# A change to a kernel

A Trainium2 kernel in raw Bass. Each change is traced through the code before it is run; then its result is given, and at the end why.

## The inputs

From the reference program:

~~~python
D_MODEL = 1024
BATCH = 1
SEQ = 256
DEPTH = 2
N_BRANCH = 4
BRANCH_W = 256
GM_GROUPS = 4
GM_CHUNK = 128
GM_GD = BRANCH_W // GM_GROUPS
POOL_WINDOWS = (2, 4, 8, 16)
POOL_GD = BRANCH_W // len(POOL_WINDOWS)
ATT_HEADS = 4
ATT_HD = BRANCH_W // ATT_HEADS
IDX_HEADS = 4
IDX_HD = 32
TOPK_MAX = 256
Q_BLOCK = 128
REL_BUCKETS = 32
REL_MAX_DIST = 128
CONV_K = 31
D_FF = 2816
EPS = 1e-6
IN_SIZES = (2 * BRANCH_W, BRANCH_W, BRANCH_W, BRANCH_W, BRANCH_W, IDX_HEADS * IDX_HD, IDX_HD, IDX_HEADS, 2 * BRANCH_W, N_BRANCH * D_MODEL)
IN_COLS = 2 * BRANCH_W + 4 * BRANCH_W + IDX_HEADS * IDX_HD + IDX_HD + IDX_HEADS + 2 * BRANCH_W + N_BRANCH * D_MODEL
HEAD_DIM = 64
ROPE_DIM = HEAD_DIM // 4
ROPE_THETA = 500000.0
NEG_INF = -1e30
RMS_EPS = 1e-6
NSA_HEADS = 4
NSA_CMP_LEN = 32
NSA_CMP_STRIDE = 16
NSA_CMP_HIDDEN = 128
NSA_SEL_LEN = 64
NSA_SEL_TOPK = 16
NSA_WINDOW = 512
NSA_FORCE_SCORE = 1e4
DIL_PATTERNS = ((128, 1), (512, 4), (2048, 16))
DIL_HEADS_PER_GROUP = 2
def setup_inputs(seed=0):
    out = dict(first_inputs(seed))
    for name, value in second_inputs(seed + 1).items():
        if name != "x":
            out[name + "_2"] = value
    return out
def setup_inputs(seed=0):
    import zlib
    import numpy as np
    out = dict(_drawn_inputs(seed))
    spreads = {}
    factors = {'gm_v_g': 3.156,
     'conv_b': 2.726,
     'conv_ln_b': 4.887,
     'ada_b_2': 5.201,
     'norm_g_2': 6.042,
     'nsa_cmp_pe_2': 8.0,
     'nsa_cmp_w1_2': 2.702,
     'fox_f_bias_2': 3.029}
    for name, (base, spread) in spreads.items():
        noise = np.random.default_rng([zlib.crc32(name.encode()), seed]).standard_normal(out[name].shape)
        drawn = base * np.exp(spread * noise) if base else spread * noise
        out[name] = jnp.asarray(drawn.astype(out[name].dtype))
    for name, factor in factors.items():
        out[name] = (out[name] * factor).astype(out[name].dtype)
    return out
~~~

## The kernel

This version passes the check below. Parts that the changes do not touch are left out, as marked.

~~~python
from contextlib import ExitStack
import numpy as np
import concourse.bass as bass
from concourse import mybir
F32 = mybir.dt.float32
F32R = mybir.dt.float32r
ALU = mybir.AluOpType
ACT = mybir.ActivationFunctionType
AX = mybir.AxisListType
P = 128
D = 1024
C = D // P
T = 256
# ... lines 14 to 46 left out
ROPED = [0, 1, 3, 4, 5]
CHUNK2 = {"w0": 0, "w1": 1, "d2": 2, "f0": 3, "f1": 4, "f2": 5}
SIDE1 = {2: ["gm0"], 3: ["gm1"], 4: ["pool0"], 5: ["pool1"], 7: ["idx 0"], 8: ["idx 1"], 9: ["convh"],
         **{10 + j: [f"top {j}", f"tap {j}"] for j in range(8)},
         18: ["qk 0"], 19: ["ln1"], 20: ["tr 0", "qk 1"], 21: ["ln2"], 22: ["pv 0", "tr 1"], 23: ["pv 1", "ln3"]}
class Counts:
    def __init__(self, known=None):
        self.known, self.order, self.section, self.layer, self.newest = known, {}, "setup", 0, {}
    def done(self, who, what):
        names = self.order.setdefault((who, self.section), {})
        assert what not in names, what
        names[what] = len(names) + 1
        self.newest[who] = what
        return 1
    def at(self, who, what, section=None):
        if self.known is None:
            return 1
        section = section or self.section
        value = self.known[(who, section)][what]
        for s, times in (("setup", 1), ("block1", DEPTH), ("block2", DEPTH), ("end", 1)):
            if s == section:
                break
            value += times * len(self.known.get((who, s), {}))
        if section == self.section and section.startswith("block"):
            return value + self.layer * len(self.known[(who, section)])
        return value + ((DEPTH - 1) * len(self.known[(who, section)]) if section.startswith("block") else 0)
def spread(ap, at, n):
    dims = [list(d) for d in ap.ap]
    dims.insert(at, [0, n])
    return bass.AP(ap.tensor, ap.offset, dims)
def window(ap, dims):
    return bass.AP(ap.tensor, ap.offset, [list(ap.ap[0])] + [list(d) for d in dims])
def program(nc, known, i, out):
    m = Counts(known)
    at, done = m.at, m.done
    with ExitStack() as ctx:
        def sb(name, shape, dt=F32):
            return ctx.enter_context(nc.sbuf_tensor(name, shape, dt))
# ... lines 85 to 90 stand in the diff
        NH = sb("NH", [P, C, T], F32R)
        NL = sb("NL", [P, C, T], F32R)
        T8 = sb("T8", [P, C, T])
        BH = sb("BH", [P, 8, T], F32R)
        BL = sb("BL", [P, 8, T], F32R)
        arena = sb("arena", [P, 21700])
        used = {"shared": 0, "block1": 0, "block2": 0}
        def place(where, *shape):
            size = int(np.prod(shape))
            a = used[where] + (used["shared"] if where != "shared" else 0)
            used[where] += size
            assert used["shared"] + max(used["block1"], used["block2"]) <= 21700
            v = arena[:, a:a + size]
            if len(shape) == 2:
                v = v.rearrange("p (a b) -> p a b", b=shape[1])
            if len(shape) == 3:
                v = v.rearrange("p (a b c) -> p a b c", b=shape[1], c=shape[2])
            return v
        ident = place("shared", P)
        tri = place("shared", T)
        causal = place("shared", CAUSAL)
        mean_d = place("shared", P)
        mean_w = place("shared", P)
        eps = place("shared", 1)
        rms = place("shared", 3, T)
        vrow = place("shared", P)
        vec = place("shared", P)
        vec0 = place("shared", 16)
        cond = place("shared", C)
        mods = place("shared", DEPTH, 72)
        modl = place("shared", 72)
        gains = place("shared", 48)
        acc_ada = place("shared", 2 * T)
        PT = place("shared", 2, CAUSAL)
        NM = place("shared", 10, 4)
        DEN = place("shared", 10, 4)
        FAC = place("shared", 10, 4)
        G = place("block1", 32, T)
# ... lines 129 to 154 left out
        QT, KT, VT, VG = (T8[:, 2 * k:2 * k + 2, :] for k in range(4))
        ADA = ((0, ADA_V), (ADA_V, 2 * T - ADA_V))
        ADW = [G[:, 8:24, :].rearrange("p c t -> p (c t)")[:, C * o:C * (o + w)].rearrange("p (c n) -> p c n", n=w) for o, w in ADA]
# ... lines 158 to 179 left out
        PTC = T8[:, 0:4, :]
        FM = T8[:, 4:7, :].rearrange("p a t -> p (a t)").rearrange("p (e k) -> p e k", e=2)
# ... lines 182 to 200 left out
        Z = T8[:, 0:4, :].rearrange("p (r a) t -> p r a t", r=2)
        RT = T8[:, 4:8, :].rearrange("p (r a) t -> p r a t", r=2)
# ... lines 203 to 205 left out
        ps = ctx.enter_context(nc.psum_tensor("ps", [P, 8, 512], F32))
# ... lines 207 to 224 left out
        stored = sem("stored")
        pe_done, act_done, dve_done, pool_done = sem("pe_done"), sem("act_done"), sem("dve_done"), sem("pool_done")
# ... lines 227 to 236 left out
        def _(sp):
# ... lines 238 to 242 left out
            def cols(slot, a, b, n):
                return raw[:, slot, 0:8 * n].rearrange("p (c n) -> p c n", n=n)[:, :, a:b]
# ... lines 245 to 248 left out
            def down(w, i):
                view = w.rearrange("(k p) n -> p k n", p=P)
                return [(lambda s: raw[:, s, 0:1024], view[:, 2 * i, :]),
                        (lambda s: raw[:, s, 1024:2048], view[:, 2 * i + 1, :])]
            def halves(w, a, n):
                view = w.rearrange("(c p) n -> p c n", p=P)
                return [(lambda s, h=h: raw[:, s, 0:8 * n].rearrange("p (c n) -> p c n", n=n)[:, 4 * h:4 * h + 4, :],
                         view[:, 4 * h:4 * h + 4, a:a + n]) for h in range(2)]
            def rows(w, k):
                view = w.rearrange("(k p) n -> p k n", p=P)
                return [(lambda s, j=j: raw[:, s, 1024 * j:1024 * j + 1024], view[:, k + j, :]) for j in range(2)]
# ... lines 260 to 267 left out
            sp.dma_start(T8[:, :, :].rearrange("p (a b) t -> p a (b t)", a=2),
                         i["x"][0].rearrange("(a p) d -> p a d", p=P)).then_inc(const_in, 16)
            for n, (dst, src) in enumerate([
                (ident, i["ident"]), (tri, i["tri"]), (causal, i["causal"]), (RC.rearrange("p a b -> p (a b)"), i["rcount"]),
# ... lines 272 to 283 left out
            for block in (1, 2):
                m.section = f"block{block}"
                with sp.Fori(0, DEPTH) as l:
# ... lines 287 to 289 left out
                    else:
                        gu1, dn1 = i["ffn_w_in_2"][l, 0], i["ffn_w_out_2"][l, 0]
                        gu2, dn2 = i["ffn_w_in_2"][l, 1], i["ffn_w_out_2"][l, 1]
                    ffn(block, l, 0, gu1, dn1)
                    for u in range(UNITS):
                        if block == 1:
                            if u < BR1:
                                pieces = halves(i["w_in"][l], *COLS1[u])
                            elif u < OUT1:
                                pieces = rows(i["w_branch"][l, u - BR1], 0)
                            else:
                                pieces = halves(i["w_out"][l], 256 * (u - OUT1), 256)
                        else:
                            if u in (W1_U, W1_U + 1):
                                pieces = [(lambda s, kv=kv: raw[64 * kv:64 * kv + 64, s, 0:2048].rearrange("p (j n) -> p j n", n=P),
                                           i["nsa_cmp_w1_2"][l, kv, 1024 * (u - W1_U):1024 * (u - W1_U) + 1024, :]
                                           .rearrange("(j d) n -> d j n", d=64)) for kv in range(2)]
                            elif u < BR2:
                                parts = COLS2[u]
                                if len(parts) == 1:
                                    pieces = halves(i["mix_w_in_2"][l], *parts[0])
                                else:
                                    n = parts[0][1] + parts[1][1]
                                    view = i["mix_w_in_2"][l].rearrange("(c p) n -> p c n", p=P)
                                    pieces = []
                                    for k, (a, w) in enumerate(parts):
                                        o = 0 if k == 0 else parts[0][1]
                                        pieces.append((lambda s, o=o, w=w, n=n: cols(s, o, o + w, n), view[:, :, a:a + w]))
                            elif u == BR2:
                                pieces = rows(i["br_w_nsa_2"][l], 0)
                            elif u == BR2 + 1:
                                pieces = rows(i["br_w_fox_2"][l], 0)
                            elif u == BR2 + 2:
                                pieces = [(lambda s: raw[:, s, 0:1024], i["br_w_fox_2"][l, 256:384, :]),
                                          (lambda s: raw[:, s, 1024:2048], i["br_w_dil_2"][l])]
                            else:
                                pieces = halves(i["mix_w_out_2"][l], 256 * (u - OUT2), 256)
                        load(block, l, 11 + u // 3, u % 3, pieces)
# ... lines 328 to 334 stand in the diff
            m.section = "setup"
            nc.gpsimd.memset(eps, EPS).then_inc(pool_done, done("pool", "eps"))
            nc.gpsimd.memset(mean_d, 1.0 / D).then_inc(pool_done, done("pool", "mean_d"))
            nc.gpsimd.memset(mean_w, 1.0 / 256).then_inc(pool_done, done("pool", "mean_w"))
            def small(dst, src):
                pool.dma_start(dst, src).then_inc(small_in, 16)
            def take_wait(k):
                nc.gpsimd.tensor_tensor(pool_tick[:, k:k + 1], eps, eps, ALU.mult)
            def load_rows(block, l):
                def rows(dst, src):
                    pool.dma_start(dst, src).then_inc(rows_in, 16)
                if block == 1:
                    for name, row, n in (("ffn1_pre_g", V1_PRE1, 8), ("ffn1_post_g", V1_POST1, 8), ("mix_pre_g", V1_PREM, 8),
                                         ("mix_post_g", V1_POSTM, 8), ("ffn2_pre_g", V1_PRE2, 8), ("ffn2_post_g", V1_POST2, 8),
                                         ("pool_scale", V1_PS, 2), ("conv_b", V1_CB, 2), ("conv_ln_g", V1_LG, 2), ("conv_ln_b", V1_LB, 2)):
                        rows(vrow[row:row + n], i[name][l].rearrange("(c p) -> c p", p=P))
                    rows(vrow[V1_DW:V1_N], i["conv_dw"][l].rearrange("j (c p) -> (j c) p", p=P))
                else:
                    rows(vrow[V2_G:V2_B], i["norm_g_2"][l].rearrange("k (c p) -> (k c) p", p=P))
                    rows(vrow[V2_B:V2_PE], i["ada_b_2"][l].rearrange("(k p) -> k p", p=P))
                    rows(vrow[V2_PE:V2_N].rearrange("p (v d) -> p v d", v=2), i["nsa_cmp_pe_2"][l].rearrange("v j d -> j v d"))
            def ada(l, s):
                w = i["ada_w_2"][l].rearrange("(c p) n -> p c n", p=P)
                with pool.Fori(0, 9) as k:
                    a = 18 * l + 9 * s + k
                    for h, (o, n) in reversed(list(enumerate(ADA))):
                        pool.wait_ge(ada_sum[h], a + 1)
                        pool.dma_start(ADW[h], w[:, :, bass.ds(512 * (9 * s + k) + o, n)]).then_inc(ada_in[h], 16)
                    pool.wait_ge(ada_in[1], 16 * (a + 1))
                    nc.gpsimd.tensor_tensor(ADW[1], ADW[1], spread(cond, 2, ADA[1][1]), ALU.mult).then_inc(ada_fold, 1)
                    for n, half in enumerate((4, 2)):
                        pool.wait_ge(ada_fold, 3 * a + n + 1)
                        nc.gpsimd.tensor_tensor(ADW[1][:, 0:half], ADW[1][:, 0:half], ADW[1][:, half:2 * half], ALU.add).then_inc(ada_fold, 1)
                    pool.wait_ge(ada_fold, 3 * a + 3)
                    pool.wait_ge(ada_out, a + 1)
                    nc.gpsimd.tensor_tensor(acc_ada[:, ADA_V:], ADW[1][:, 0], ADW[1][:, 1], ALU.add).then_inc(ada_sum[1], 1)
            def update(name, x):
                h, pair = HG[:, 6:8, :], XT[:, 6:8, :]
# ... lines 373 to 387 left out
            for block in (1, 2):
# ... lines 389 to 398 left out
                with pool.Fori(0, DEPTH) as l:
# ... lines 400 to 422 left out
                    for u in range(UNITS):
# ... lines 424 to 444 left out
                        if block == 1 and u in (BR1 + 1, BR1 + 2):
                            k = u - BR1
                            for b in range(4):
# ... lines 448 to 451 left out
                                nc.gpsimd.tensor_tensor(T8[:, pair, :], (G if k == 1 else T8)[:, pair, :], G[:, 8 * k + 2 * b:8 * k + 2 * b + 2, :],
                                                        ALU.add).then_inc(pool_done, done("pool", f"sum {k} {b}"))
                        if block == 2 and u == BR2 + 2:
                            for b in range(4):
                                pair = slice(2 * b, 2 * b + 2)
                                pool.wait_ge(dve_done, at("dve", "gated 1" if b == 3 else f"gated 1 {b}"))
                                nc.gpsimd.tensor_tensor(T8[:, pair, :], G2[:, pair, :], G2[:, 16 + 2 * b:18 + 2 * b, :],
# ... lines 459 to 466 left out
        def split_pieces(block, pos, s, dst):
            u = pos - UNITS
            if block == 1 and u == IDX_U:
                a, b = dst[:, s, 0:8 * 260].rearrange("p (c n) -> p c n", n=260), raw[:, s, 0:8 * 164].rearrange("p (c n) -> p c n", n=164)
# ... lines 471 to 478 left out
            return [(dst[:, s, 0:n], raw[:, s, 0:n])]
        @block_.scalar
        def _(act):
            def split_hi(block, l, q, s, pos=0):
# ... lines 483 to 485 left out
                for dst, src in split_pieces(block, pos, s, hi):
                    last = nc.scalar.activation(dst, src, ACT.Copy)
# ... lines 488 to 495 left out
            def squares(name, x, block):
                for b in UPDATES[block]:
# ... lines 498 to 501 left out
                    nc.scalar.activation(T8[:, 2 * b:2 * b + 2, :], XT[:, 2 * b:2 * b + 2, :], ACT.Square)\
                        .then_inc(act_done, done("act", f"{name} sq{b}"))
                root(name, 3)
            def pre(name, shift):
                for c in range(C):
                    act.wait_ge(dve_done, at("dve", f"{name} n{c}"))
                    if shift is None:
                        ins = nc.scalar.activation(NH[:, c, :], T8[:, c, :], ACT.Copy)
                    else:
                        ins = nc.scalar.activation(NH[:, c, :], T8[:, c, :], ACT.Identity, bias=modl[:, shift + c:shift + c + 1])
# ... lines 512 to 519 left out
            def post(name, block, l, before, q, gain):
                nc.scalar.activation(rms[:, 0, 0:1], eps, ACT.Sqrt)
                for b in range(4):
                    down_out(block, l, before, q, b)
                    nc.scalar.activation(T8[:, 2 * b:2 * b + 2, :].rearrange("p a t -> p (a t)"), ps[:, 4 + b, :],
                                         ACT.Square).then_inc(act_done, done("act", f"{name} sq{b}"))
                for b in UPDATES[1]:
                    for c in (2 * b, 2 * b + 1):
                        ins = nc.scalar.activation(HG[:, c, :], ps[:, 4 + b, T * (c % 2):T * (c % 2) + T], ACT.Copy, scale=gain[:, c:c + 1])
# ... lines 529 to 533 left out
            def hidden_parts(F, f, place=0):
                for k in range(2):
                    act.wait_ge(hidden_ready, NF * F + f + k + 1)
                    nc.scalar.activation(BH[:, place + k, :], HF[:, k, :], ACT.Copy).then_inc(hidden_hi, 1)
# ... lines 538 to 569 left out
            def turned_out(g):
                act.wait_ge(pe_done, at("pe", f"tr {g}"))
                for e in range(2):
                    last = nc.scalar.activation(PT[:, e, :], ps[:, 5 + e, 0:CAUSAL], ACT.Copy)
                last.then_inc(act_done, done("act", f"pt {g}"))
            def heads_out(name, chunk):
                act.wait_ge(pe_done, at("pe", f"pv {name}"))
                nc.scalar.activation(BH[:, chunk, :], ps[:, 7, 0:T], ACT.Copy).then_inc(act_done, done("act", f"bh {chunk}"))
            def evac1(l, u):
# ... lines 579 to 583 left out
                elif u == POOL_U:
                    act.wait_ge(pool_done, at("pool", "pads"))
                    ins = nc.scalar.activation(PZ[:, :, 16:16 + T], bank.rearrange("p (a t) -> p a t", a=2), ACT.Copy)
                elif u in (Q_U, K_U, V_U, IDX_U, CONV_A):
                    dst = {Q_U: QT, K_U: KT, V_U: VT, IDX_U: QKI, CONV_A: CA}[u]
                    ins = nc.scalar.activation(dst, bank.rearrange("p (a t) -> p a t", a=2), ACT.Copy)
                    if u == IDX_U:
                        ins = nc.scalar.activation(WI.rearrange("p a b -> p (a b)"), ps[:, 7, 0:8], ACT.Copy, scale=0.5)
# ... lines 592 to 599 left out
            def side1(l, work):
                if work == "gm1":
                    act.wait_ge(dve_done, at("dve", "b0"))
                    nc.scalar.activation(BH[:, 0:2, :], BT, ACT.Copy).then_inc(act_done, done("act", "bh b0"))
                elif work == "pool1":
                    act.wait_ge(pe_done, at("pe", "pw"))
                    act.wait_ge(dve_done, at("dve", "bl b0"))
                    for c in range(2):
                        ins = nc.scalar.activation(BT[:, c, :], ps[:, 3, T * c:T * c + T], ACT.Copy, scale=vec[:, V1_PS + c:V1_PS + c + 1])
                    ins.then_inc(act_done, done("act", "b1"))
                    act.wait_ge(act_done, at("act", "b1"))
                    nc.scalar.activation(BH[:, 2:4, :], BT, ACT.Copy).then_inc(act_done, done("act", "bh b1"))
# ... lines 612 to 629 left out
                elif work == "ln3":
# ... lines 631 to 636 left out
                    nc.scalar.activation(BH[:, 6:8, :], BT, ACT.Copy).then_inc(act_done, done("act", "bh b3"))
# ... lines 638 to 641 left out
            def evac2(l, u):
# ... lines 643 to 646 left out
                if u in ROPED:
                    if u in ROPED[2:]:
                        act.wait_ge(dve_done, at("dve", f"rope {({3: 1, 4: 0, 5: 3})[u]}"))
                    ins = nc.scalar.activation(Z[:, u % 2], pair, ACT.Copy)
                elif u == VG_U:
                    v = bank[:, 0:280].rearrange("p (a t) -> p a t", a=2)
                    nc.scalar.activation(VSW, v, ACT.Copy)
                    ins = nc.scalar.activation(GT, v[:, :, 128:140], ACT.Sigmoid)
                elif u in (FQK_U, FQK_U + 1, FQK_U + 2):
                    ins = nc.scalar.activation(FQK[:, 2 * (u - FQK_U):2 * (u - FQK_U) + 2, :], pair, ACT.Copy)
                elif u == DV_U or u == FV_U:
                    ins = nc.scalar.activation((DV if u == DV_U else FV)[:, :, 0:T], pair, ACT.Copy)
                elif u == DVF_U:
                    for t in range(2):
                        src = (bank, ps[:, 6, :])[t]
                        nc.scalar.activation(DV[:, t, T:T + P], src[:, 0:P], ACT.Copy)
                        nc.scalar.activation(FV[:, t, T:T + P], src[:, P:T], ACT.Copy)
                        ins = nc.scalar.activation(FL[:, t, 0:6], src[:, T:T + 6], ACT.Copy)
# ... lines 665 to 670 left out
            def side2(l, work):
                what, _, g = work.partition(" ")
                if work == "dup":
                    act.wait_ge(pe_done, at("pe", "dup"))
                    nc.scalar.activation(KSD, ps[:, 3, :].rearrange("p (a t) -> p a t", a=2), ACT.Copy).then_inc(act_done, done("act", "ksd"))
                elif work == "ke":
                    act.wait_ge(dve_done, at("dve", "ke"))
                    act.wait_ge(pool_done, at("pool", "pads"))
                    for kv in range(2):
                        rows = slice(64 * kv, 64 * kv + 64)
                        ins = nc.scalar.activation(KEH[rows, :, 16 * kv:16 * kv + 16], KE[rows].rearrange("p a t -> p (a t)")
                                                   .rearrange("p (j n) -> p j n", n=16), ACT.Copy)
# ... lines 683 to 690 left out
                elif work == "fox":
                    act.wait_ge(pe_done, at("pe", "fox"))
                    nc.scalar.activation(CT, ps[:, 7, 0:16].rearrange("p (a b) -> p a b", a=2), ACT.Copy)
                    for k, b in enumerate((3, 4)):
                        nc.scalar.activation(CS[:, 2 * k:2 * k + 2, :], ps[:, b, :].rearrange("p (a t) -> p a t", a=2), ACT.Copy)
                    for k in range(2):
                        ins = nc.scalar.activation(CS[:, 4 + k, :], ps[:, 5 + k, 0:T], ACT.Copy)
# ... lines 698 to 701 left out
                elif work == "hidt":
                    act.wait_ge(pe_done, at("pe", "hidt"))
                    nc.scalar.activation(HID.rearrange("p a b -> p (a b)"), ps[:, 3, 448:480], ACT.Copy).then_inc(act_done, done("act", "hidt"))
                elif work == "w2":
                    act.wait_ge(pe_done, at("pe", "w2"))
                    nc.scalar.activation(KC2, ps[:, 3, 384:400], ACT.Copy)
                    nc.scalar.activation(VC2[0:16], ps[0:16, 4, 384:448], ACT.Copy).then_inc(act_done, done("act", "w2"))
# ... lines 709 to 711 left out
                elif work == "ctr":
                    act.wait_ge(pe_done, at("pe", "ctr"))
                    for e in range(2):
                        ins = nc.scalar.activation(PTC[0:16, 2 * e:2 * e + 2, :], ps[0:16, 5 + e, :].rearrange("p (a t) -> p a t", a=2), ACT.Copy)
# ... lines 716 to 733 left out
            def gated_parts():
                for b in range(4):
                    act.wait_ge(dve_done, at("dve", f"y {b}"))
                    nc.scalar.activation(NH[:, 2 * b:2 * b + 2, :], T8[:, 2 * b:2 * b + 2, :], ACT.Copy).then_inc(act_done, done("act", f"yh {b}"))
            m.section = "setup"
            act.wait_ge(pe_done, at("pe", "vec0"))
            nc.scalar.activation(vec0, ps[:, 0, 0:16], ACT.Copy).then_inc(act_done, done("act", "vec0"))
# ... lines 741 to 743 left out
            nc.scalar.activation(bias_rows.rearrange("p a b -> p (a b)")[0:4], ps[0:4, 1, :], ACT.Copy).then_inc(act_done, done("act", "bias rows"))
            act.wait_ge(pe_done, at("pe", "xT"))
            for b in range(4):
                ins = nc.scalar.activation(XT[:, 2 * b:2 * b + 2, :].rearrange("p a t -> p (a t)"), ps[:, 4 + b, :], ACT.Copy)
            ins.then_inc(act_done, done("act", "XT"))
            act.wait_ge(act_done, at("act", "XT"))
            act.wait_ge(pool_done, at("pool", "eps"))
            squares("next", None, 2)
            act.wait_ge(pe_done, at("pe", "TB"))
            for h in range(4):
                ins = nc.scalar.activation(TB[:, h, :], ps[:, h, 0:CAUSAL], ACT.Copy, scale=8.0)
            ins.then_inc(act_done, done("act", "TB"))
            for block in (1, 2):
                m.section = f"block{block}"
                with act.Fori(0, DEPTH) as l:
                    m.layer = l
                    split_hi(block, l, 0, 0)
                    act.wait_ge(pe_done, at("pe", "vec"))
                    n = V1_N if block == 1 else V2_N
                    nc.scalar.activation(vec[:, 0:n], ps[:, 1, 0:n], ACT.Copy).then_inc(act_done, done("act", "vec"))
                    if block == 2:
                        act.wait_ge(dve_done, at("dve", "gains"))
                    F = ((block - 1) * DEPTH + l) * 2
                    shifts = (None, None, None) if block == 1 else (0, 24, 48)
                    pre("pre1", shifts[0])
                    split_hi(block, l, 0, 1)
                    ffn(block, l, 0, F, False)
                    if block == 1:
                        post("post1", block, l, "pre1", 10, vec[:, V1_POST1:V1_POST1 + 8])
                    squares("prem", "x1", block)
                    pre("prem", shifts[1])
                    for u in range(UNITS):
                        p = u + 2
                        split_hi(block, l, 11 + p // 3, p % 3, UNITS + p)
                        exps(block, (SIDE1 if block == 1 else SIDE2).get(u - 1, ()))
                        (evac1 if block == 1 else evac2)(l, u)
                        for work in (SIDE1 if block == 1 else SIDE2).get(u, ()):
                            settle()
                            (side1 if block == 1 else side2)(l, work)
                        if u == (BR1 + 3 if block == 1 else BR2 + 2):
                            gated_parts()
                    if block == 1:
                        post("postm", block, l, "prem", 21, vec[:, V1_POSTM:V1_POSTM + 8])
                    squares("pre2", "xm", block)
                    pre("pre2", shifts[2])
                    ffn(block, l, 22, F + 1, True)
                    if block == 1:
# ... lines 791 to 799 stand in the diff
            def mine(what):
                dve.wait_ge(dve_done, at("dve", what))
            def settle():
                mine(m.newest["dve"])
            def take_wait():
                nc.vector.memset(tick[:, 0:1], 0.0)
            def split_lo(block, l, q, s, pos=0):
                dve.wait_ge(hi_ready, unit_number(block, l, 3 * q + s) + 1)
                for (dst, src), (part, _) in zip(split_pieces(block, pos, s, lo), split_pieces(block, pos, s, hi)):
                    last = nc.vector.tensor_tensor(dst, src, part.bitcast(F32), ALU.subtract)
                last.then_inc(lo_ready, 1)
            def inverse_root(name, v, plus, r, root, step):
                dve.wait_ge(act_done, at("act", name + " root"))
                nc.vector.reciprocal(r, root).then_inc(dve_done, done("dve", name + " recip"))
                mine(name + " recip")
                nc.vector.scalar_tensor_tensor(out=step, in0=v, scalar=plus, in1=r, op0=ALU.add, op1=ALU.mult).then_inc(dve_done, done("dve", name + " vr"))
                mine(name + " vr")
                nc.vector.scalar_tensor_tensor(out=step, in0=step, scalar=-0.5, in1=r, op0=ALU.mult, op1=ALU.mult)\
                    .then_inc(dve_done, done("dve", name + " vrr"))
                mine(name + " vrr")
                nc.vector.scalar_tensor_tensor(out=r, in0=step, scalar=1.5, in1=r, op0=ALU.add, op1=ALU.mult)\
                    .then_inc(dve_done, done("dve", name + " rstd"))
                mine(name + " rstd")
            def mean_square(name, bank=3, o=0):
                inverse_root(name, ps[:, bank, o:o + T], EPS, rms[:, 1, :], rms[:, 0, :], rms[:, 2, :])
            def pre(name, gain, shift):
                def scaled(c):
                    nc.vector.scalar_tensor_tensor(out=T8[:, c, :], in0=XT[:, c, :], scalar=gain[:, c:c + 1], in1=rms[:, 1, :],
                                                   op0=ALU.mult, op1=ALU.mult).then_inc(dve_done, done("dve", f"{name} n{c}"))
                scaled(0)
                for c in range(C):
                    if c + 1 < C:
                        scaled(c + 1)
                    dve.wait_ge(act_done, at("act", f"{name} h{c}"))
                    part = NH[:, c, :].bitcast(F32)
                    if shift is None:
                        ins = nc.vector.tensor_tensor(NL[:, c, :], T8[:, c, :], part, ALU.subtract)
                    else:
                        ins = nc.vector.scalar_tensor_tensor(out=NL[:, c, :], in0=T8[:, c, :], scalar=modl[:, shift + c:shift + c + 1],
                                                             in1=part, op0=ALU.add, op1=ALU.subtract)
                    ins.then_inc(dve_done, done("dve", f"{name} l{c}"))
            def post(name, x):
# ... lines 842 to 847 left out
                for b in range(3):
# ... lines 849 to 851 left out
                    pair = XT[:, 2 * b:2 * b + 2, :]
                    nc.vector.tensor_tensor(pair, pair, HG[:, 2 * b:2 * b + 2, :], ALU.add).then_inc(dve_done, done("dve", f"{x} {b}"))
                mine(x + " 2")
            def gated_add(gate, x, l, before, q):
                for c in range(C):
# ... lines 857 to 864 left out
                    ins = nc.vector.scalar_tensor_tensor(out=XT[:, c, :], in0=ps[:, 4 + c // 2, T * (c % 2):T * (c % 2) + T],
                                                         scalar=gate[:, c:c + 1], in1=XT[:, c, :], op0=ALU.mult, op1=ALU.add)
# ... lines 867 to 878 left out
            def ada_column(a):
                dve.wait_ge(ada_in[0], 16 * (a + 1))
                for c in range(C):
# ... lines 882 to 887 left out
                    ins.then_inc(ada_step if c < C - 1 else ada_sum[0], 1)
# ... lines 889 to 1179 left out
            def gated(gates, n, last, sum_before):
                def rest(b):
                    dve.wait_ge(act_done, at("act", f"yh {b}"))
                    nc.vector.tensor_tensor(NL[:, 2 * b:2 * b + 2, :], T8[:, 2 * b:2 * b + 2, :], NH[:, 2 * b:2 * b + 2, :].bitcast(F32),
                                            ALU.subtract).then_inc(dve_done, done("dve", f"yl {b}"))
                for b in range(4):
# ... lines 1186 to 1188 left out
                    if last:
                        mine(f"gated {n}" if b == 3 else f"gated {n} {b}")
                        dve.wait_ge(pool_done, at("pool", f"{sum_before} {b}"))
                        y = T8[:, 2 * b:2 * b + 2, :]
# ... lines 1193 to 1236 left out
                    if block == 1:
                        post("post1", "x1")
                    else:
                        gated_add(posts[0], "x1", l, "pre1", 10)
                    mean_square("prem")
                    pre("prem", pres[1], shifts[1])
                    for u in range(UNITS):
                        p = u + 2
                        if block == 2 and u == BR2 + 2:
                            gated(G2[:, 16:24, :], 1, False, None)
                        split_lo(block, l, 11 + p // 3, p % 3, UNITS + p)
                        factors(block, (SIDE1 if block == 1 else SIDE2).get(u - 1, ()))
                        for work in (SIDE1 if block == 1 else SIDE2).get(u, ()):
                            if work[:3] not in ("top", "tap"):
                                settle()
                            (side1 if block == 1 else side2)(l, work)
                        if block == 1 and BR1 <= u < OUT1:
                            k = u - BR1
                            gated(G[:, 8 * k:8 * k + 8, :], k, k == 3, "sum 2")
                        if block == 2 and BR2 <= u < OUT2:
                            k = u - BR2
                            if k != 1:
                                if k == 2:
                                    gated(G2[:, 8:16, :], 2, True, "sum 1")
                                else:
                                    gated(G2[:, 0:8, :], 0, False, None)
                    if block == 1:
                        post("postm", "xm")
                    else:
                        gated_add(posts[1], "xm", l, "prem", 21)
                    mean_square("pre2")
                    pre("pre2", pres[2], shifts[2])
                    ffn(block, l, 22, F + 1, True, 1)
                    if block == 1:
                        post("post2", "x2")
                    else:
                        gated_add(posts[2], "x2", l, "pre2", 32)
                    mean_square("next")
            m.section = "end"
# ... lines 1276 to 1282 stand in the diff
                nc.tensor.matmul(ps[:, 3, 0:1], zero[:, 0:P], zero[:, 0:1], start=True, stop=True)
            def ready(block, l, q, s):
                pe.wait_ge(lo_ready, unit_number(block, l, 3 * q + s) + 4)
            def three(dst, wh, wl, xh, xl, start, stop, weights_still=True, skip=False):
                pairs = ((wh, xh), (wh, xl), (wl, xh)) if weights_still else ((xh, wh), (xh, wl), (xl, wh))
                for k, (a, b) in enumerate(pairs):
                    last = nc.tensor.matmul(dst, a, b, start=start and k == 0, stop=stop and k == 2, skip_group_check=skip)
                return last
            def channels(dst, s, n, a, xh=NH, xl=NL):
                for c in range(C):
                    wh, wl = (v[:, s, n * c + a:n * c + a + P] for v in (hi, lo))
                    last = three(dst, wh, wl, xh[:, c, :], xl[:, c, :], c == 0, c == C - 1)
                return last
            def tokens(dst, s, n, a, w, t):
                for c in range(C):
                    wh, wl = (v[:, s, n * c + a:n * c + a + w] for v in (hi, lo))
                    x = slice(P * t, P * t + P)
                    last = three(dst, wh, wl, NH[:, c, x], NL[:, c, x], c == 0, c == C - 1, False)
                return last
            def pre(name, order=(0, 1, 2, 3)):
                for n, b in enumerate(order):
                    pe.wait_ge(act_done, at("act", f"{name} sq{b}"))
                    for c in (2 * b, 2 * b + 1):
                        last = nc.tensor.matmul(ps[:, 3, 0:T], mean_d, T8[:, c, :], start=n == 0 and c % 2 == 0, stop=n == 3 and c % 2 == 1)
                last.then_inc(pe_done, done("pe", name + " stat"))
                if name != "next":
                    stay_warm(WARM_PRE if name[:3] == "pre" else WARM_POST)
            def stay_warm(n):
                for _ in range(n):
                    nc.tensor.matmul(ps[:, 2, :], zero[:, 0:P], zero[:, P:640], start=True, stop=True)
            def first_channels(name, dst, s):
                for c in range(C):
                    if name != "y":
                        pe.wait_ge(dve_done, at("dve", f"{name} l{c}"))
                    elif c % 2 == 0:
                        pe.wait_ge(dve_done, at("dve", f"yl {c // 2}"))
                    for h in range(2):
                        wh, wl = (v[:, s, T * c + P * h:T * c + P * h + P] for v in (hi, lo))
                        last = three(dst[:, T * h:T * h + T], wh, wl, NH[:, c, :], NL[:, c, :], c == 0 and h == 0, c == C - 1, skip=True)
                return last
            def ffn(block, l, b, F, name, half):
# ... lines 1324 to 1334 left out
                def down(q, s, i, final):
                    ready(block, l, q, s)
                    pe.wait_ge(hidden_lo, NF * F + 2 * i + 2)
                    for n in range(2 * C):
                        k, j = (n // 2, n % 2) if final else (n % C, n // C)
                        o = 1024 * j + P * k
                        last = three(ps[:, 4 + k // 2, T * (k % 2):T * (k % 2) + T], hi[:, s, o:o + P], lo[:, s, o:o + P],
                                     BH[:, j + 2 * final, :], BL[:, j + 2 * final, :], False, final and j == 1, skip=True)
                        if final and n % 4 == 3 and n < 15:
# ... lines 1344 to 1372 left out
            def turned(p_tile, g, slot, free):
# ... lines 1374 to 1376 left out
                for e in range(2):
                    for k in range(3):
                        last = nc.tensor.transpose(ps[:, 5 + e, P * k:P * k + P], p_tile[:, 2 * slot + e, P * k:P * k + P], ident)
# ... lines 1380 to 1419 left out
            def branch_unit(s, n, chunks, first, final):
                base = 4 * (1 - n % 2)
                for k in range(C):
                    if k % 2 == 0 and first and n >= 2:
                        pe.wait_ge(dve_done, at("dve", f"gated {n - 2}" if k == 6 else f"gated {n - 2} {k // 2}"))
                    for j, (o, chunk) in enumerate(chunks):
                        last = three(ps[:, base + k // 2, T * (k % 2):T * (k % 2) + T], hi[:, s, o + P * k:o + P * k + P],
                                     lo[:, s, o + P * k:o + P * k + P], BH[:, chunk, :], BL[:, chunk, :],
                                     first and j == 0 and k % 2 == 0, final and j == len(chunks) - 1, skip=True)
                    if k % 2 and final:
                        done_one = last
                        if k == C - 1:
# ... lines 1432 to 1440 left out
            def side1(l, work):
                what, _, g = work.partition(" ")
                if work == "gm0":
                    for k in range(4):
                        last = nc.tensor.transpose(ps[:, 3, P * k:P * k + P], WS[:, k, :], ident)
# ... lines 1446 to 1531 left out
            def side2(l, work):
# ... lines 1533 to 1558 left out
                elif work == "hidt":
                    pe.wait_ge(act_done, at("act", "hid"))
                    take_wait()
                    nc.tensor.transpose(ps[:, 3, 448:480], HT[0:32, :], ident[0:32, 0:32]).then_inc(pe_done, done("pe", "hidt"))
# ... lines 1563 to 1575 left out
                elif work == "ctr":
                    pe.wait_ge(dve_done, at("dve", "pc"))
                    pe.wait_ge(act_done, at("act", "pt 2"))
                    for e in range(2):
                        for j in range(2):
                            for t in range(2):
                                o = T * j + P * t
                                last = nc.tensor.matmul(ps[0:16, 5 + e, o:o + P], PC[:, 4 * e + 2 * j + t, :], ident, start=True, stop=True)
# ... lines 1584 to 1610 left out
            nc.tensor.transpose(ps[:, 0, 0:16], vrow[0:16, :], ident[0:16, 0:16]).then_inc(pe_done, done("pe", "vec0"))
            nc.tensor.matmul(ps[0:4, 1, :], WI.rearrange("p a b -> p (a b)")[0:32, 0:4], onehot.rearrange("p a b -> p (a b)")[0:32],
                             start=True, stop=True).then_inc(pe_done, done("pe", "bias rows"))
            x_in = T8[:, :, :].rearrange("p (a b) t -> p a (b t)", a=2)
            for c in range(C):
                for t in range(2):
                    o = T * (c % 2) + P * t
                    last = nc.tensor.transpose(ps[:, 4 + c // 2, o:o + P], x_in[:, t, P * c:P * c + P], ident)
            last.then_inc(pe_done, done("pe", "xT"))
            pe.wait_ge(pool_done, at("pool", "mean_w"))
            pe.wait_ge(lo_ready, 3)
            pre("next")
            pe.wait_ge(const_in, 16 * 13)
            pe.wait_ge(dve_done, at("dve", "next rstd"))
            for h in range(4):
                for t, (o, w) in enumerate(SPAN):
                    last = nc.tensor.matmul(ps[:, h, o:o + w], flip, brev[:, 2 * h + t, 0:w], start=True, stop=True)
            last.then_inc(pe_done, done("pe", "TB"))
            pe.wait_ge(pool_done, at("pool", "mean_w"))
            pe.wait_ge(act_done, at("act", "TB"))
            nc.tensor.matmul(ps[0:1, 0, 0:1], zero[:, 0:1], zero[:, 0:1], start=True, stop=True).then_inc(unit_used, 3)
            for block in (1, 2):
                m.section = f"block{block}"
                with pe.Fori(0, DEPTH) as l:
                    m.layer = l
                    pe.wait_ge(rows_in, rows_target(block, l))
                    n = V1_N if block == 1 else V2_N
                    nc.tensor.transpose(ps[:, 1, 0:n], vrow[0:n, :], ident[0:n, 0:n]).then_inc(pe_done, done("pe", "vec"))
                    stay_warm(WARM_PRE)
                    pe.wait_ge(act_done, at("act", "vec"))
                    F = ((block - 1) * DEPTH + l) * 2
                    ffn(block, l, 0, F, "pre1", 0)
                    if block == 1:
                        pre("post1")
                    pe.wait_ge(small_in, small_target(block, l))
                    pre("prem", UPDATES[block])
                    for u in range(UNITS):
                        (unit1 if block == 1 else unit2)(l, u)
                        for work in (SIDE1 if block == 1 else SIDE2).get(u, ()):
                            (side1 if block == 1 else side2)(l, work)
                    if block == 1:
                        pre("postm")
                    pre("pre2", UPDATES[block])
                    ffn(block, l, 22, F + 1, "pre2", 1)
                    if block == 1:
# ... lines 1656 to 1667 stand in the diff
    k = np.arange(P)
    t = np.arange(T)
    c = {"ident": np.eye(P, dtype=f), "flip": np.eye(P, dtype=f)[::-1].copy()}
    c["tri"] = np.concatenate([(k[:, None] <= k[None]).astype(f), np.ones((P, P), f)], 1)
    def causal_tiles(seen):
        return np.concatenate([np.where(seen(P * i + k[:, None], np.arange(w)[None]), 0, NEG).astype(f) for i, (_, w) in enumerate(SPAN)], 1)
    c["causal"] = causal_tiles(lambda t, s: s <= t)
    c["dilated"] = np.concatenate([causal_tiles(lambda t, s, w=w, d=d: (s <= t) & ((t - s) % d == 0) & (t - s <= w))
                                   for w, d in ((128, 1), (512, 4), (2048, 16))], 1)
    windows = np.array([2, 4, 8, 16]).reshape(2, 2)
    c["rcount"] = np.concatenate([1 / np.minimum(t[None] + 1, windows[h][k // 64][:, None]) for h in range(2)], 1).astype(f)
    n = np.arange(T)
    large = 16 + (np.log(np.maximum(n, 1).astype(f) / f(16)) / f(np.log(128 / 16)) * f(16)).astype(np.int32)
    bucket = np.where(n < 16, n, np.minimum(large, 31))
    onehot = np.zeros((32, 512), f)
    onehot[bucket, T - 1 - n] = 1
    c["onehot"] = onehot
    inv = f(500000.0) ** (-np.arange(0, 16, 2, dtype=f) / f(16))
    ang = (t.astype(f)[:, None] * inv[None]).T
    cos, sin = np.ones((P, T), f), np.zeros((P, T), f)
    swap = np.zeros((P, P), f)
    for base in (0, 64):
        for r in range(8):
            cos[base + r] = cos[base + 8 + r] = np.cos(ang[r])
            sin[base + r] = sin[base + 8 + r] = np.sin(ang[r])
            swap[base + 8 + r, base + r] = -1
            swap[base + r, base + 8 + r] = 1
    c["rope"], c["swap"] = np.concatenate([cos, sin], 1), swap
    half = np.eye(64, dtype=f)
    z = np.zeros((64, P), f)
    both = np.concatenate([half, half], 1)
    c["dup"] = np.concatenate([np.concatenate([both, z]), np.concatenate([z, both])], 1)
    end = 16 * np.arange(16) + 31
    keep = np.concatenate([(end[None] <= P * i + k[:, None]) & (np.arange(16)[None] < 15) for i in range(2)], 1)
    c["cmp_keep"], c["cmp_add"] = keep.astype(f), np.where(keep, 0, NEG).astype(f)
    return c
_INS = ['x', 'ffn1_pre_g', 'ffn1_post_g', 'ffn1_w_gu', 'ffn1_w_down', 'mix_pre_g', 'mix_post_g', 'w_in', 'gm_v_g', 'gm_ws', 'gm_b',
        'pool_w', 'pool_scale', 'conv_dw', 'conv_b', 'conv_ln_g', 'conv_ln_b', 'w_branch', 'w_out', 'ffn2_pre_g', 'ffn2_post_g',
        'ffn2_w_gu', 'ffn2_w_down', 'rel_bias', 'c_2', 'ada_w_2', 'ada_b_2', 'norm_g_2', 'final_norm_g_2', 'ffn_w_in_2', 'ffn_w_out_2',
# ... lines 1707 to 1709 left out
    ins = {n: nc.dram_tensor(f"in_{n}", s, mybir.dt.float32, kind="ExternalInput").ap() for n, s in shapes.items()}
# ... lines 1711 to 1723 left out
~~~

## The check

Each version is built for the chip and then run in the instruction-level simulator with its race detector on. The run must end, and the outputs must be finite and agree with the reference within bounds. A version can fail by a data race, a semaphore race, a deadlock, NaN or inf, wrong values, a read of memory that it has not written, or a refusal by the build. The simulator fills memory that was never written with NaN and refuses most reads of bytes that still belong to an earlier tile.

## Change 1, to the kernel above

~~~diff
--- before.py
+++ after.py
@@ -85,6 +85,7 @@
         def sem(name):
             return ctx.enter_context(nc.semaphore(name))
         raw = sb("raw", [P, RING, SLOT])
+        OUT = raw[:, 0, 0:2048].rearrange("p (b t) -> p b t", t=T)
         hi = sb("hi", [P, RING, SLOT], F32R)
         lo = sb("lo", [P, RING, SLOT], F32R)
         XT = sb("XT", [P, C, T])
@@ -328,7 +329,7 @@
                     ffn(block, l, 22, gu2, dn2)
             sp.wait_ge(act_done, at("act", "out", "end"))
             sp.dma_start(out[0].rearrange("(a p) d -> p a d", p=P),
-                         XT[:, :, :].rearrange("p (a b) t -> p a (b t)", a=2)).then_inc(stored, 16)
+                         OUT.rearrange("p (a b) t -> p a (b t)", a=2)).then_inc(stored, 16)
             sp.wait_ge(stored, 16)
         @block_.gpsimd
         def _(pool):
@@ -791,9 +792,10 @@
                         post("post2", block, l, "pre2", 32, vec[:, V1_POST2:V1_POST2 + 8])
                     squares("next", "x2", block)
             m.section = "end"
-            act.wait_ge(pe_done, at("pe", "out"))
-            for b in range(8):
-                ins = nc.scalar.activation(XT[:, b, :], ps[:, b, 0:T], ACT.Copy)
+            for j in range(4):
+                act.wait_ge(pe_done, at("pe", f"out {j}"))
+                for b in (j, 4 + j):
+                    ins = nc.scalar.activation(OUT[:, b, :], ps[:, b, 0:T], ACT.Copy)
             ins.then_inc(act_done, done("act", "out"))
         @block_.vector
         def _(dve):
@@ -1276,7 +1278,8 @@
             for c in range(C):
                 ins = nc.vector.scalar_tensor_tensor(out=T8[:, c, :], in0=XT[:, c, :], scalar=vec0[:, 8 + c:9 + c], in1=rms[:, 1, :],
                                                      op0=ALU.mult, op1=ALU.mult)
-            ins.then_inc(dve_done, done("dve", "final n"))
+                if c % 2:
+                    ins.then_inc(dve_done, done("dve", f"final n{c // 2}"))
         @block_.tensor
         def _(pe):
             def take_wait():
@@ -1656,12 +1659,13 @@
                         pre("post2")
                     pre("next", UPDATES[block])
             m.section = "end"
-            pe.wait_ge(dve_done, at("dve", "final n"))
-            for t in range(2):
-                for c in range(C):
-                    b, o = 4 * t + c // 2, P * (c % 2)
-                    last = nc.tensor.transpose(ps[:, b, o:o + P], T8[:, c, P * t:P * t + P], ident)
-            last.then_inc(pe_done, done("pe", "out"))
+            for j in range(4):
+                pe.wait_ge(dve_done, at("dve", f"final n{j}"))
+                for c in (2 * j, 2 * j + 1):
+                    for t in range(2):
+                        o = P * (c % 2)
+                        last = nc.tensor.transpose(ps[:, 4 * t + j, o:o + P], T8[:, c, P * t:P * t + P], ident)
+                last.then_inc(pe_done, done("pe", f"out {j}"))
     return m
 def constants():
     f = np.float32
~~~

### Trace

1. The hunks, in order.
 - Hunk 1 adds `OUT = raw[:, 0, 0:2048]`, viewed as [128, 8, 256]. It is a view of ring slot 0 and allocates nothing.
 - Hunk 2 makes the final store read `OUT` instead of `XT`; its semaphores stay `act_done` and `stored`.
 - Hunk 3 replaces the one ScalarE wait on `out` by four waits on `out 0..3`, each followed by copies of banks j and 4+j into `OUT`.
 - Hunk 4 replaces the single `final n` increment on VectorE by four, `final n0..3`, at odd c.
 - Hunk 5 makes TensorE wait per pair, transpose two chunks into banks j and 4+j, and increment `out j`.

2. Shape and legality of `OUT`. `raw` is `sb("raw", [P, RING, SLOT])`, F32 by default. `down` already uses `raw[:, s, 1024:2048]`, and `split_pieces` uses 8*260 = 2080 columns of `dst`, with the same SLOT, so 2048 columns fit. 2048/256 = 8 rows. The regrouping `"p (a b) t -> p a (b t)"` with a=2 gives [128, 2, 1024] with b and t contiguous, the same logical shape that `XT` gave. ScalarE reads PSUM and writes F32 SBUF, which is legal. The store is SBUF to DRAM from the SP queue with no cast. No operand problem.

3. Index map. Before, b = 4*t + c//2 and o = 128*(c%2). Now j = c//2, so `ps[:, 4 * t + j, o:o + P]` is the same address.
 - Trip j=0: c=0 goes to banks 0 and 4, columns 0:128; c=1 goes to banks 0 and 4, columns 128:256.
 - Trip j=2: c=4 and 5 go to banks 2 and 6.
 - Trip j=3: c=6 and 7 go to banks 3 and 7.
 ScalarE copies `ps[:, b, 0:T]` into `OUT[:, b, :]` for b = 0,4 then 1,5 then 2,6 then 3,7. All eight rows are covered once. Row b=4a+j lands at token half a, model columns 256*j to 256*j+255, as `out` expects. Values and coverage hold.

4. Semaphore counts. In section `end` VectorE names `final n0` at c=1, `n1` at c=3, `n2` at c=5 and `n3` at c=7; all are distinct, so the assertion in `done` holds. `at` adds 1, 2, 3, 4 to all increments of earlier sections. TensorE's `out 0..3` likewise give 1..4. The waits are made with `m.section = "end"`, so the lookup finds these keys. `out` on ScalarE remains one increment, attached to `ins` after b=7. `at("act", "out", "end")` in the store therefore still resolves. Each semaphore is raised by one engine only, in its program order, so an earlier count cannot be met by a later increment. Could an unseen line still look up the old `final n` or `out`? The printed users are both changed. Nothing printed remains on the old names.

5. Deadlock. VectorE waits for nothing new in its loop. TensorE trip j waits only for VectorE, ScalarE trip j only for TensorE, and the store only for ScalarE. The chain is acyclic.

6. Does `final n0` cover T8 chunk 0 as well as chunk 1? The increment sits on c=1, and c=0 precedes it on VectorE. The Trainium skill states that the ScalarE, VectorE and GpSimdE queues are strict FIFO and that the next Vector op starts after the pipe drains, while warning that a following same-engine reader is not protected. Here the reader is TensorE, behind a completion increment on the later instruction, so both chunks have finished. Trip 3 reads c=6,7 behind the increment of c=7. Meanwhile VectorE writes only later chunks of T8. Closed.

7. PSUM banks, because TensorE now starts earlier. Three overlaps need checking.
 - VectorE's last PSUM read: `inverse_root` reads bank 3 in the `vr` step, and `mine(name + " rstd")` comes after it. `gated_add` reads banks 4..7 before `mean_square("next")`. The final loop reads only `XT`, `vec0` and `rms`. So when `final n0` fires, no VectorE PSUM access is pending.
 - ScalarE's earlier reads, including the root of `next`: VectorE waits `name + " root"`, which follows all other ScalarE work of the layer, before it produces rstd. They precede `final n0`.
 - New overlap: while ScalarE copies banks 0 and 4, TensorE may write 1 and 5, then 2 and 6, then 3 and 7. Banks j and 4+j are never touched again after `out j`. The Trainium skill states that collisions are between engines on the same bank and quadrant, and that different banks run clean.
 No bank conflict results.

8. Does `out j` mean that all four transposes of trip j have landed? `last` is c=2j+1, t=1, and the increment is on that transpose itself. The Trainium skill states that matmuls start and complete in program order and that an engine-attached update fires on completion. Banks j and 4+j are then both ready. Each region is written by one transpose, so nothing relies on accumulation.

9. Who else still uses `raw` slot 0 when ScalarE writes `OUT[:, 0, :]`? This is the new storage and the main suspicion.
 - Incoming loads: `sp` emits loads only inside the block loops; the last is `ffn(block, l, 22, gu2, dn2)` of layer 1 in block 2. `split_hi` on ScalarE consumes units; its wait on the load is among the lines left out. Its activation reads `raw`, and `split_lo` waits `hi_ready` for that unit. Every layer begins with `split_hi(block, l, 0, 0)`, and `end` has no load. Each consumed load had landed before its split.
 - ScalarE's own reads of `raw`: they precede the `hi_ready` increments that VectorE waited for, and VectorE's `final n0` comes after, through TensorE, back to ScalarE.
 - VectorE's reads: `split_lo` reads `raw` and its last piece increments `lo_ready`; TensorE's `ready` waits for that before its matmuls, all earlier in TensorE's order than `out 0`. VectorE's own order to `final n0` gives a second path.
 So the write is ordered after all printed readers and writers of slot 0. `hi` and `lo`, which TensorE reads, are separate tensors.

10. Why `XT` could not stay the target: with pairwise overlap, ScalarE writing row 4 after `out 0` could meet VectorE still reading `XT[:, 4, :]` at c=4. The old single wait forbade that, and the new target `OUT` removes the conflict. VectorE reads XT and writes T8, while ScalarE writes `raw`; these are disjoint tensors.

11. The store. `sp.wait_ge(act_done, at("act", "out", "end"))` waits on the last ScalarE copy, and the seven earlier copies precede it in a strict FIFO. All 2048 columns are written by then. `sp.wait_ge(stored, 16)` still ends the kernel. No unwritten byte is read.

12. Weighing. Index map, counts, bank use and T8 order all close. The riskiest new access is the ScalarE write into `raw` slot 0. It is closed by `pe.wait_ge(dve_done, at("dve", f"final n{j}"))` followed by `act.wait_ge(pe_done, at("pe", f"out {j}"))`, which stand after every split of every load. The unprinted `load` and `ffn` bodies are a residue. The forecast is that the version passes.

Verdict before the run: it passes the check (chance of passing: 93 in 100).

### Result

The version passed the check.

## Why change 1 passed

A near version failed with a data race:

~~~text
RaceCondition: Single-core race (core 0)
WRITE(XT) without proper synchronization with prior op READ(XT) which is DVE instruction #2195, but this WRITE is only synchronized with DVE instructions through #2192.
Prior Instruction I-6923 : DVE TensorScalarPtr out=[dt.float32@T8_set+1024:[[2048, 128], [1, 256]]] in=[dt.float32@XT_set+1024:[[2048, 128], [1, 256]], dt.float32@arena_set+2061:[[21700, 128], [1, 1]], dt.float32@arena_set+1281:[[21700, 128], [1, 256]]] op0=AluOpType.mult reverse0=False op1=AluOpType.mult reverse1=False apply_transpose=False is_tensor_scalar_addr=False is_scalar_tensor_tensor=True is_tensor_tensor_scan=False negate_second_output=False 
[cut]
~~~

From that version to this one:

~~~diff
--- before.py
+++ after.py
@@ -86,4 +86,5 @@
             return ctx.enter_context(nc.semaphore(name))
         raw = sb("raw", [P, RING, SLOT])
+        OUT = raw[:, 0, 0:2048].rearrange("p (b t) -> p b t", t=T)
         hi = sb("hi", [P, RING, SLOT], F32R)
         lo = sb("lo", [P, RING, SLOT], F32R)
@@ -329,5 +330,5 @@
             sp.wait_ge(act_done, at("act", "out", "end"))
             sp.dma_start(out[0].rearrange("(a p) d -> p a d", p=P),
-                         XT[:, :, :].rearrange("p (a b) t -> p a (b t)", a=2)).then_inc(stored, 16)
+                         OUT.rearrange("p (a b) t -> p a (b t)", a=2)).then_inc(stored, 16)
             sp.wait_ge(stored, 16)
         @block_.gpsimd
@@ -795,5 +796,5 @@
                 act.wait_ge(pe_done, at("pe", f"out {j}"))
                 for b in (j, 4 + j):
-                    ins = nc.scalar.activation(XT[:, b, :], ps[:, b, 0:T], ACT.Copy)
+                    ins = nc.scalar.activation(OUT[:, b, :], ps[:, b, 0:T], ACT.Copy)
             ins.then_inc(act_done, done("act", "out"))
         @block_.vector
~~~

The pairwise tail lets ScalarE begin copying after `out 0`, when VectorE is known only to have reached `final n0`, that is c=1. ScalarE's first trip writes rows 0 and 4. Row 4 of `XT` is the input of VectorE's c=4 step, so the destination is where the change could most easily have broken.

The line that keeps it right is `nc.scalar.activation(OUT[:, b, :], ps[:, b, 0:T], ACT.Copy)`, with `OUT` in `raw` slot 0. VectorE's remaining final steps never touch those bytes, and the printed splits of the ring come before the final section on their engines.

The near version kept the four waits but wrote `XT[:, b, :]`. Its message shows a VectorE read at `XT_set+1024`; 1024/256 is row 4. It is DVE instruction #2195, while the write was ordered only through #2192. Three steps apart matches c=4 against c=1. The part of the message shown here does not print the writing instruction; it is likely the b=4 copy. In the original kernel the single `final n` wait stood after all eight reads and protected the same lines. The rule comes from the message: a write needs synchronization with the earlier read of the same bytes.

On a chip. No chip run of this version is shown, and a pass in the simulator leaves that open.

The trace in hindsight. The forecast was right. Step 9, on `raw` slot 0, decided it, and step 10 named the near version's fault exactly: row 4 written after `out 0` while c=4 may still be reading.

Step 6 has one false reason: "the next Vector op starts after the pipe drains". The Vector page adds that a next op which is not held starts earlier. The step's conclusion does not need it.

Step 9 rested partly on the left-out wait in `split_hi` and the bodies of `load` and `ffn`; step 9 says so of the wait, step 12 of the bodies. The simulator's pass settles the doubts on slot 0 and old semaphore names for this check only.

To carry over. When one wait on a finished loop is split into waits per piece, list for each piece which rows the consumer writes and which the producer has still to read; here piece 0 also wrote row 4. A new target needs its own check of earlier users.
